# A change to a kernel

A Trainium2 kernel in raw Bass. Each change is traced through the code before it is run; then its result is given, and at the end why.

## The inputs

From the reference program:

~~~python
D_MODEL = 1024
BATCH = 1
SEQ = 1024
DEPTH = 2
DEC_BATCH = 8
DEC_SEQ = 4
PAST_LEN = 1024
PAGE_SIZE = 128
MIX_WIDTH = D_MODEL
M_HEADS = 4
M_DV = (MIX_WIDTH // 2) // M_HEADS
M_DK = M_DV // 2
M_WIDTH = M_HEADS * M_DV
M_CHUNK = 64
GATE_CAP = 15.0
A_HEADS = 4
A_NOPE = 128
A_ROPE = 64
A_DV = (MIX_WIDTH - M_WIDTH) // A_HEADS
A_WIDTH = A_HEADS * A_DV
Q_RANK = 384
KV_RANK = 256
LAT_DIM = KV_RANK + A_ROPE
ROPE_THETA = 10000.0
Q_BLOCK = 128
D_FF = 2816
CONV_W = 3
PLE_DIM = 256
EPS = 1e-6
IN_SIZES = (M_HEADS * M_DK, M_HEADS * M_DK, M_WIDTH, M_WIDTH, M_HEADS, M_HEADS, Q_RANK, KV_RANK, A_ROPE)
kernel_name = 'hymba_mlstm_mla_convffn_step'
~~~

The reference program's inputs, by name, type and shape:

~~~text
x_prompt: float32 [1, 1024, 1024]
x_sample: float32 [8, 4, 1024]
p_prompt: float32 [2, 1, 1024, 256]
p_sample: float32 [2, 8, 4, 256]
cache_mla: float32 [2, 80, 128, 320]
state_mlstm_C: float32 [2, 8, 4, 64, 128]
state_mlstm_n: float32 [2, 8, 4, 64]
state_mlstm_m: float32 [2, 8, 4]
state_ffn_conv: float32 [2, 8, 2, 5632]
page_table: int32 [8, 8]
norm_mix: float32 [2, 1024]
w_in: float32 [2, 1024, 2248]
m_gate_bias: float32 [2, 2, 4]
m_norm: float32 [2, 4, 128]
mla_q_norm: float32 [2, 384]
mla_w_uq: float32 [2, 384, 768]
mla_kv_norm: float32 [2, 256]
mla_w_uk: float32 [2, 256, 4, 128]
mla_w_uv: float32 [2, 256, 4, 128]
w_out: float32 [2, 1024, 1024]
norm_ffn: float32 [2, 1024]
ffn_w_up: float32 [2, 1024, 5632]
ffn_conv: float32 [2, 3, 5632]
ffn_conv_b: float32 [2, 5632]
ffn_w_down: float32 [2, 2816, 1024]
ple_norm: float32 [2, 1024]
ple_w_gate: float32 [2, 1024, 1024]
ple_w_proj: float32 [2, 256, 1024]
final_norm: float32 [1024]
~~~

## The kernel

This version passes the check below. Parts that the changes do not touch are left out, as marked.

~~~python
import contextlib
from contextlib import ExitStack
import numpy as np
import concourse.bass as bass
from concourse import mybir
F32 = mybir.dt.float32
F32R = mybir.dt.float32r
I32 = mybir.dt.int32
ALU = mybir.AluOpType
ACT = mybir.ActivationFunctionType
AXX = mybir.AxisListType.X
P = 128
D_MODEL, SEQ, DEPTH = 1024, 1024, 2
DEC_BATCH, DEC_SEQ, PAGE, N_PAGES = 8, 4, 128, 8
M_HEADS, M_DK, M_DV = 4, 64, 128
A_HEADS, A_NOPE, A_ROPE, A_DV = 4, 128, 64, 128
Q_RANK, KV_RANK = 384, 256
D_FF, CONV_W, PLE_DIM = 2816, 3, 256
EPS, GATE_CAP, ROPE_THETA = 1e-6, 15.0, 10000.0
KX = D_MODEL // P
NS = DEC_BATCH * DEC_SEQ
NT = SEQ + NS
NC = 3
CH = NT // NC
TT = SEQ // P + 1
NTP = TT * P
JW = 2048
FT = D_FF // P
# ... lines 29 to 40 left out
V_MIX, V_FFN, V_PLE, V_MN, V_QN, V_KVN, V_GB = 0, 8, 16, 24, 28, 31, 33
V_CW = 35
V_CB = V_CW + 2 * FT * CONV_W
V_N = V_CB + 2 * FT
class Phase:
    def __init__(self, nc, names):
        self.nc, self.stack = nc, ExitStack()
        self.by_name = {}
        for name, count in names.items():
            got = [self.stack.enter_context(nc.semaphore(f"{name}_{i}")) for i in range(count)]
            self.by_name[name] = got if count > 1 else got[0]
        self.all = [s for g in self.by_name.values() for s in (g if isinstance(g, list) else [g])]
# ... lines 53 to 60 left out
def phase(nc, **names):
    ph = Phase(nc, names)
    with nc.Block() as block:
        yield ph, block
    ph.close()
class Chain:
    def __init__(self, eng, sem, base=0):
        self.eng, self.sem, self.base, self.n = eng, sem, base, 0
# ... lines 69 to 72 left out
RING = dict(stage_loaded=2, hi_made=1, lo_made=1)
class WeightRing:
    def __init__(self, nc, st, ph, name, slots=2):
        self.ph = ph
        self.stage = st.enter_context(nc.sbuf_tensor(f"{name}_weight_stage", [P, slots, JW], F32))
        self.parts = st.enter_context(nc.sbuf_tensor(f"{name}_weight_parts", [P, slots, 2, JW], F32R))
    def load(self, sp, j, src, width, slot=None, half=None, free=None):
        slot = j % 2 if slot is None else slot
        if free is None:
            free = j >= 2
        if free:
            sp.wait_ge(self.ph["lo_made"], j - 1)
        sp.dma_start(self.stage[:, slot, 0:width], src).then_inc(self.ph["stage_loaded"][slot], 16)
    def hi(self, act, j, width, used=None, slot=None, half=None, dst=None):
        slot = j % 2 if slot is None else slot
        half = j // 2 if half is None else half
        act.wait_ge(self.ph["stage_loaded"][slot], (half + 1) * 16)
        if used is not None:
            act.wait_ge(*used)
        dst = self.parts[:, slot] if dst is None else dst
        act.activation(dst[:, 0, 0:width], self.stage[:, slot, 0:width], ACT.Copy).then_inc(self.ph["hi_made"], 1)
    def lo(self, dve, j, width, slot=None, dst=None):
        slot = j % 2 if slot is None else slot
        dve.wait_ge(self.ph["hi_made"], j + 1)
        dst = self.parts[:, slot] if dst is None else dst
        dve.tensor_tensor(dst[:, 1, 0:width], self.stage[:, slot, 0:width], dst[:, 0, 0:width].bitcast(F32),
                          ALU.subtract).then_inc(self.ph["lo_made"], 1)
# ... lines 100 to 103 left out
class Core:
    def __init__(self, op):
        self.const_in = op["const_in"]
        self.cos_sin = op["cos_sin"]
        self.reset_rows = op["reset_rows"]
        self.x_in = op["x_in"]
        self.p_in = op["p_in"]
        self.vec_in = op["vec_in"]
        self.final_in = op["final_in"]
        self.w_in = op["w_in"]
        self.w_uq = op["w_uq"]
        self.w_ukv = op["w_ukv"]
        self.w_ukT = op["w_ukT"]
        self.w_out = op["w_out"]
        self.w_up = op["w_up"]
        self.w_down = op["w_down"]
        self.w_gate = op["w_gate"]
        self.w_proj = op["w_proj"]
        self.cache = op["cache"]
        self.page_table = op["page_table"]
        self.state_in = op["state_in"]
        self.m_in = op["m_in"]
        self.conv_in = op["conv_in"]
        self.y_out = op["y_out"]
        self.lat_out = op["lat_out"]
        self.state_p_out = op["state_p_out"]
        self.state_s_out = op["state_s_out"]
        self.m_out = op["m_out"]
        self.conv_out = op["conv_out"]
def ds1(i):
# ... lines 134 to 167 stand in the diff
        self.ph, self.core = ph, core
        self.sq = st.enter_context(nc.sbuf_tensor(f"{name}_squares", [P, 2, CH], F32))
    def square(self, act, X, g):
# ... lines 171 to 173 left out
        dst = self.core.norm[:, chunk(c)] if t == 0 else self.sq[:, g % 2, :]
# ... lines 175 to 183 left out
def first_squares(nc, core):
    with ExitStack() as st:
        X = st.enter_context(nc.sbuf_tensor("x_first", [P, KX, NT], F32))
        ph, block = st.enter_context(phase(nc, **SQUARES, x_loaded=KX, x_stored=KX))
# ... lines 188 to 198 left out
        def _(act):
            for g in range(KX * NC):
                if g % NC == 0:
                    act.wait_ge(ph["x_loaded"][g // NC], 16)
                squares.square(act, X, g)
        @block.vector
        def _(dve):
            for g in range(KX * NC):
                squares.add(dve, g)
# ... lines 208 to 221 stand in the diff
        @block.tensor
        def _(pe):
            norm.sums(pe)
        @block.scalar
        def _(act):
            norm.root(act)
        @block.vector
        def _(dve):
# ... lines 230 to 256 stand in the diff
        @block.sync
        def _(sp):
            n_og = 0
# ... lines 260 to 272 left out
            for j in range(2, FMJ + TMJ):
                weights(j)
                if j - 2 < FMJ:
# ... lines 276 to 282 stand in the diff
            for i in range(2):
                sp.wait_ge(ph["og_stored"][i], 16 * 6)
        @block.gpsimd
        def _(pool):
            pool.memset(vTM[:, :, :, M_DV:M_DV + 1], 1.0).then_inc(ph["ones_made"], 1)
# ... lines 288 to 320 stand in the diff
                    act.wait_ge(ph["mm_done"], g + 1)
# ... lines 322 to 373 stand in the diff
                                x = [H[:, i, k, chunk(c)] for i in range(2)]
                                mm = product3(pe, ps[:, g % NB, 0:CH], w, x, k == 0, k == KX - 1)
                            else:
                                w = [W[:, i, k * 256:(k + 1) * 256] for i in range(2)]
                                at = t * P if t < TT - 1 else NT - P
# ... lines 379 to 387 left out
        ph, block = st.enter_context(phase(nc, loaded=1, act_done=1, dve_done=1, tr_done=1, zeroed=1,
                                           m_ready=1, m_stored=1))
        ps = core.psum
# ... lines 391 to 468 left out
        def sb(name, shape):
            return st.enter_context(nc.sbuf_tensor(name, shape, F32))
# ... lines 471 to 479 left out
        ph, block = st.enter_context(phase(
            nc, zeroed=1, bcast_done=1, kT_done=1, s_done=1, num_done=1, upd_done=1, kT_made=1,
            dm_made=1, decay_made=1, qa_made=1, sd_made=1, kw_made=1, den_step=1, h_made=1,
            state_made=1, sq_step=1, stored=1))
        ps = core.psum
# ... lines 485 to 623 left out
        def sb(name, shape):
            return st.enter_context(nc.sbuf_tensor(name, shape, F32))
# ... lines 626 to 637 left out
        ph, block = st.enter_context(phase(nc, loaded=1, bcast_done=1, kT_done=1, s_done=1, num_done=1,
                                           upd_done=1, kT_made=1, step=1, decay_made=1, kwb_made=1,
                                           state_made=1, sq_step=1, stored=1))
        ps = core.psum
# ... lines 642 to 749 left out
        og = st.enter_context(nc.sbuf_tensor("og_all", [P, 4, NT], F32))
        rt = st.enter_context(nc.sbuf_tensor("h_rms", [P, 2, 4 * TT], F32))
        ph, block = st.enter_context(phase(nc, loaded=1, rt_made=1, rs_step=1, hn_made=1, tr_done=1,
                                           cat_made=1))
        ps = core.psum
# ... lines 755 to 793 left out
def mla_queries(nc, core, cq, ckv, kr, cqp, latp, qn, qr):
    l = core.l
    with ExitStack() as st:
        sq = st.enter_context(nc.sbuf_tensor("mla_sq", [P, 2, NTP], F32))
# ... lines 798 to 800 left out
        ph, block = st.enter_context(phase(
            nc, **RING, pad=1, cs_loaded=1, sq_made=1, sq_used=1, rt_made=1, rs_made=1, rb_done=1,
            scaled=1, ahi_made=1, alo_made=1, mm_done=1, bank_free=1, rot_done=1, rope_step=1, ropec=1, roped=1,
            lat_stored=1))
        ring = WeightRing(nc, st, ph, "mla_queries")
        ps = core.psum
        W = 3 * 256
        NB = 3
# ... lines 809 to 898 left out
            def low(i):
                src, _, dst, k = tiles[i]
                dve.wait_ge(ph["ahi_made"], i + 1)
                dve.tensor_tensor(dst[:, 1, k, :], src, dst[:, 0, k, :].bitcast(F32), ALU.subtract)\
                   .then_inc(ph["alo_made"], 1)
# ... lines 904 to 936 left out
def load_pages(sp, core, b, dst, loaded, part=slice(0, PW)):
# ... lines 938 to 940 left out
        src = core.cache[ds1(core.l), ds1(page), :, part].rearrange("l g p n -> (l g p) n")
# ... lines 942 to 945 left out
        ph, block = st.enter_context(phase(nc, **RING, mm_done=1, kn_made=1, vt_made=1))
        ring = WeightRing(nc, st, ph, "mla_expand", slots=1)
        ps = core.psum
# ... lines 949 to 994 left out
        ph, block = st.enter_context(phase(
            nc, s_done=1, masked=1, max_step=1, neg_made=1,
            exp_done=1, rec_step=1, p_made=1, tr_done=1, pt_made=1, o_done=1, o_used=1, pages_loaded=1))
        ps = core.psum
        QT = SEQ // P
        blocks = [(h, i) for h in range(A_HEADS) for i in range(QT)]
        groups = [[(n, j0, min(j0 + 4, i + 1)) for j0 in range(0, i + 1, 4)] for n, (h, i) in enumerate(blocks)]
# ... lines 1002 to 1108 left out
        def sb(name, shape, dt=F32):
            return st.enter_context(nc.sbuf_tensor(name, shape, dt))
# ... lines 1111 to 1124 left out
        ph, block = st.enter_context(phase(
            nc, w_loaded=1, pages_loaded=5, latents_loaded=3, zeroed=1, ql_done=1, q_made=1,
            new_done=1, new_made=1, s_done=1, stepd=1, exp_done=1, tr_done=1, pt_made=1, o_done=1,
            o_made=1, oT_done=1, oT_made=1, ha_done=1, ha_made=1))
        ps = core.psum
# ... lines 1130 to 1271 left out
    NB = 8
    with ExitStack() as st:
        ph, block = st.enter_context(phase(nc, **RING, **SQUARES, x_loaded=1, chi_made=1, clo_made=1, mm_done=1,
                                           x_made=1))
        squares = Squares(nc, st, ph, core, "out_projection")
        ring = WeightRing(nc, st, ph, "out_projection")
        ps = core.psum
# ... lines 1279 to 1335 left out
US = 2 + SEQ
UW = US + DEC_BATCH * (CONV_W - 1 + DEC_SEQ)
def conv_ffn(nc, core, H, X):
# ... lines 1339 to 1341 left out
    UP_G, DOWN_G = 2 * NC, KX * NC
    STEP_G = 2 * UP_G + DOWN_G
    with ExitStack() as st:
        def sb(name, shape, dt=F32):
            return st.enter_context(nc.sbuf_tensor(name, shape, dt))
        gp = sb("g_parts", [P, 2, 2, NT], F32R)
        u = sb("u_padded", [P, 2, UW])
        t = sb("conv_sum", [P, 2, NT])
        hist = sb("conv_history", [P, 2 * FT, DEC_BATCH, CONV_W - 1])
# ... lines 1351 to 1361 stand in the diff
            return row[:, US:UW].rearrange("p (b n) -> p b n", b=DEC_BATCH)
        def tokens(row):
            return row[:, SEQ:NT].rearrange("p (b n) -> p b n", b=DEC_BATCH)
# ... lines 1365 to 1373 left out
        def _(sp):
            sp.dma_start(hist[:], core.conv_in[ds1(l)].rearrange("l p f b n -> (l p) f b n"))\
              .then_inc(ph["hist_loaded"], 16)
            def load(j, slot, kind, f, free):
                w = core.w_up if kind == "up" else core.w_down
                ring.load(sp, j, w[ds1(l), ds1(f)].rearrange("l f p n -> (l f p) n"), JW, slot=slot, free=free)
# ... lines 1380 to 1390 left out
        def _(pool):
            for q in range(2):
                pool.memset(u[:, q, 0:CONV_W - 1], 0.0).then_inc(ph["zeroed"], 1)
            def tails(f):
                pool.wait_ge(ph["u_free"], f * UP_G + UP_G)
                for q in range(2):
                    at = ds1(f + q * FT)
# ... lines 1398 to 1400 left out
                op.then_inc(ph["tail_made"], 1)
            tails(0)
            tails(1)
            with pool.Fori(0, BODIES) as m:
                for i in range(4):
                    tails(m * 4 + 2 + i)
# ... lines 1407 to 1472 stand in the diff
                            dve.wait_ge(ph["conv_step"], base + 2)
                        dve.scalar_tensor_tensor(t[:, q, 0:SEQ], row[:, tap:tap + SEQ], w, t[:, q, 0:SEQ],
                                                 ALU.mult, ALU.add).then_inc(ph["conv_step"], 1)
                        dve.scalar_tensor_tensor(tokens(t[:, q]), samples(row)[:, :, tap:tap + DEC_SEQ], w,
                                                 tokens(t[:, q]), ALU.mult, ALU.add)\
                           .then_inc(ph["conv_step"], 1)
                dve.wait_ge(ph["silu_made"], f + 1)
                dve.wait_ge(ph["conv_step"], f * 8 + 8)
                dve.tensor_tensor(t[:, 1, :], t[:, 0, :], t[:, 1, :], ALU.mult).then_inc(ph["g_made"], 1)
# ... lines 1482 to 1485 left out
            def add_down(g, last=False):
                for k in range(KX):
                    for c in range(NC):
                        n = k * NC + c
                        dve.wait_ge(ph["mm_done"], g + n + 1)
                        dve.tensor_tensor(X[:, k, chunk(c)], X[:, k, chunk(c)], ps[:, (6 + n) % 8, 0:CH],
                                          ALU.add).then_inc(ph["x_made"], 1)
                        if last and n >= 2:
                            squares.add(dve, n - 2)
                if last:
# ... lines 1496 to 1529 stand in the diff
        def _(pe):
            def up(j, slot, f, down=None):
                pe.wait_ge(ph["lo_made"], j + 1)
                for q in range(2):
                    for c in range(NC):
                        pe.wait_ge(ph["u_free"], f * UP_G + (NC * q + c + 1 - UP_G))
# ... lines 1536 to 1543 left out
            def down(j, slot, i, before):
                pe.wait_ge(ph["lo_made"], j + 1)
                pe.wait_ge(ph["glo_made"], i * 2 + 2)
                for t_ in range(KX):
                    for c in range(NC):
# ... lines 1549 to 1553 left out
                        for k in range(2):
                            o = k * D_MODEL + t_ * P
                            w = [ring.parts[:, slot, i_, o:o + P] for i_ in range(2)]
                            mm = product3(pe, ps[:, (6 + n) % 8, 0:CH], w,
                                          [gp[:, i_, k, chunk(c)] for i_ in range(2)], k == 0, k == 1)
# ... lines 1559 to 1565 stand in the diff
                    (ja, _, fa, _), (jb, _, i, _), (jc, _, fc, _) = body(m)[s:s + 3]
                    up(ja, s % 2, fa)
                    down(jb, (s + 1) % 2, i, fa)
                    up(jc, s % 2, fc, down=i)
            down(3 * STEPS - 1, 0, STEPS - 1, FT - 1)
def layer_embedding(nc, core, H, X):
    l = core.l
    with ExitStack() as st:
        def sb(name, shape, dt=F32):
            return st.enter_context(nc.sbuf_tensor(name, shape, dt))
        wp = sb("proj_parts", [P, 2, JW], F32R)
        pp = sb("p_parts", [P, 2, 2, NT], F32R)
# ... lines 1578 to 1593 stand in the diff
                sp.dma_start(core.x_dram[:, k, :], X[:, k, :]).then_inc(ph["x_stored"], 16)
            sp.wait_ge(ph["x_stored"], 16 * KX)
# ... lines 1596 to 1617 stand in the diff
            act.wait_ge(ph["x_made"], KX * NC)
# ... lines 1619 to 1646 stand in the diff
                    dve.tensor_tensor(X[:, k, chunk(c)], X[:, k, chunk(c)], sg[:, g % 2, :], ALU.add)\
                       .then_inc(ph["x_made"], 1)
                    if g >= 2:
# ... lines 1650 to 1653 left out
        def _(pe):
            norm.sums(pe)
            def projection(g):
                t, c = g // NC, g % NC
                for k in range(2):
                    o = k * D_MODEL + t * P
                    w = [wp[:, q, o:o + P] for q in range(2)]
# ... lines 1661 to 1676 stand in the diff
                    w = [ring.parts[:, j % 2, q, o:o + P] for q in range(2)]
                    mm = product3(pe, ps[:, g % 4, 0:CH], w, [H[:, q, k, chunk(c)] for q in range(2)],
                                  k == 0, k == KX - 1)
                mm.then_inc(ph["mm_done"], 1)
                projection(g)
def load_phase(nc, pairs):
    with phase(nc, copied=1) as (ph, block):
# ... lines 1684 to 1688 left out
def build_program(nc, operands, n_pool):
    core = Core(operands)
    core.n_pool = n_pool
    core.x_dram = nc.dram_tensor("x_residual", (P, KX, NT), F32).ap()
    core.og_dram = nc.dram_tensor("out_gate", (P, 4, NT), F32).ap()
    with ExitStack() as whole:
        def keep(stack, name, shape, dt=F32, side=None):
            return stack.enter_context(nc.sbuf_tensor(name, shape, dt, side=side))
        core.psum = whole.enter_context(nc.psum_tensor("psum", [P, 8, 512], F32))
        core.const = keep(whole, "constants", [P, C_N])
        core.vec = keep(whole, "vectors", [P, V_N])
        core.norm = keep(whole, "norm", [P, NT])
        final = keep(whole, "final_gain", [P, KX])
        core.page_ids = keep(whole, "page_ids", [1, DEC_BATCH * N_PAGES], I32)
        core.ident = core.const[:, C_ID:C_ID + P]
        core.ones = core.const[:, C_ONE:C_ONE + P]
        core.one_col = core.const[:, C_ONE:C_ONE + 1]
        core.eps = core.const[:, C_EPS:C_EPS + 1]
# ... lines 1707 to 1709 left out
        with nc.Fori(0, DEPTH) as l:
# ... lines 1711 to 1713 left out
            with ExitStack() as mix:
                ckv = keep(mix, "ckv", [P, 2, NT])
                kr = keep(mix, "k_rope", [P, NT])
                latent = ExitStack()
                cq = keep(latent, "cq", [P, 3, NT])
                with ExitStack() as st:
                    H = keep(st, "h_parts", [P, 2, KX, NT], F32R, side="right")
# ... lines 1721 to 1799 left out
def tiles(w, width):
    L, K, N = w.shape
# ... lines 1802 to 1808 left out
def kernel(**inputs):
# ... lines 1810 to 1812 left out
    L = DEPTH
# ... lines 1814 to 1834 left out
    vec = np.zeros((L, P, V_N), np.float32)
    for at, name in ((V_MIX, "norm_mix"), (V_FFN, "norm_ffn"), (V_PLE, "ple_norm"), (V_QN, "mla_q_norm"),
                     (V_KVN, "mla_kv_norm")):
# ... lines 1838 to 1855 left out
    conv = w["state_ffn_conv"].reshape(L, DEC_BATCH, CONV_W - 1, 2 * FT, P).transpose(0, 4, 3, 1, 2)
# ... lines 1857 to 1864 left out
        "w_gate": tiles(w["ple_w_gate"], 256), "w_proj": tiles(w["ple_w_proj"], D_MODEL)[:, 0],
# ... lines 1866 to 1905 left out
~~~

## The check

Each version is built for the chip and then run in the instruction-level simulator with its race detector on. The run must end, and the outputs must be finite and agree with the reference within bounds. A version can fail by a data race, a semaphore race, a deadlock, NaN or inf, wrong values, a read of memory that it has not written, or a refusal by the build. The simulator fills memory that was never written with NaN and refuses most reads of bytes that still belong to an earlier tile.

## Change 1, to the kernel above

~~~diff
--- before.py
+++ after.py
@@ -134,34 +134,36 @@
     return bass.ds(i, 1)
 def chunk(c):
     return slice(c * CH, (c + 1) * CH)
-NORM = dict(sum_made=1, rt_made=1, rb_made=1, hf_made=1, nhi_made=1, nlo_made=1)
+NORM = dict(sum_made=1, rt_made=1, rb_made=1, nhi_made=1, nlo_made=1)
 class Norm:
-    def __init__(self, ph, core, source, scaled_to, gain, out=None):
-        self.ph, self.core, self.source, self.scaled_to = ph, core, source, scaled_to
-        self.gain, self.out = gain, out
+    ORDER = (2, 0, 1)
+    def __init__(self, ph, core, source, gain, out=None, banks=(6, 7, 5)):
+        self.ph, self.core, self.source = ph, core, source
+        self.gain, self.out, self.banks = gain, out, banks
     def sums(self, pe):
-        for c in range(NC):
-            mm = pe.matmul(self.core.psum[:, c, 0:CH], self.core.ones, self.core.norm[:, chunk(c)],
-                           start=True, stop=True)
-        mm.then_inc(self.ph["sum_made"], 1)
+        for c in self.ORDER:
+            pe.matmul(self.core.psum[:, self.banks[c], 0:CH], self.core.ones, self.core.norm[:, chunk(c)],
+                      start=True, stop=True).then_inc(self.ph["sum_made"], 1)
     def root(self, act):
-        act.wait_ge(self.ph["sum_made"], 1)
-        act.activation(self.core.norm[:].rearrange("p (c n) -> p c n", c=NC), self.core.psum[:, 0:NC, 0:CH],
-                       ACT.Sqrt, bias=self.core.eps, scale=1.0 / D_MODEL).then_inc(self.ph["rt_made"], 1)
+        for n, c in enumerate(self.ORDER):
+            act.wait_ge(self.ph["sum_made"], n + 1)
+            act.activation(self.core.norm[:, chunk(c)], self.core.psum[:, self.banks[c], 0:CH],
+                           ACT.Sqrt, bias=self.core.eps, scale=1.0 / D_MODEL).then_inc(self.ph["rt_made"], 1)
     def inverse(self, dve):
-        dve.wait_ge(self.ph["rt_made"], 1)
+        dve.wait_ge(self.ph["rt_made"], NC)
         dve.reciprocal(self.core.norm[:], self.core.norm[:]).then_inc(self.ph["rb_made"], 1)
         dve.wait_ge(self.ph["rb_made"], 1)
-    def scale(self, dve, k):
-        dve.scalar_tensor_tensor(self.scaled_to(k), self.source(k), self.gain[:, k:k + 1], self.core.norm[:],
-                                 ALU.mult, ALU.mult).then_inc(self.ph["hf_made"], 1)
+    def scale(self, dve, k, done):
+        dve.scalar_tensor_tensor(self.source(k), self.source(k), self.gain[:, k:k + 1], self.core.norm[:],
+                                 ALU.mult, ALU.mult).then_inc(done, 1)
     def high(self, act, k):
-        act.wait_ge(self.ph["hf_made"], k + 1)
-        act.activation(self.out[:, 0, k, :], self.scaled_to(k), ACT.Copy).then_inc(self.ph["nhi_made"], 1)
+        act.activation(self.out[:, 0, k, :], self.source(k), ACT.Copy, scale=self.gain[:, k:k + 1])\
+           .then_inc(self.ph["nhi_made"], 1)
     def low(self, dve, k):
         dve.wait_ge(self.ph["nhi_made"], k + 1)
-        dve.tensor_tensor(self.out[:, 1, k, :], self.scaled_to(k), self.out[:, 0, k, :].bitcast(F32),
-                          ALU.subtract).then_inc(self.ph["nlo_made"], 1)
+        dve.scalar_tensor_tensor(self.out[:, 1, k, :], self.source(k), self.gain[:, k:k + 1],
+                                 self.out[:, 0, k, :].bitcast(F32), ALU.mult, ALU.subtract)\
+           .then_inc(self.ph["nlo_made"], 1)
 SQUARES = dict(sq_made=1, sq_used=1)
 class Squares:
     def __init__(self, nc, st, ph, core, name):
@@ -208,14 +210,14 @@
 def final_norm(nc, core, gain):
     with ExitStack() as st:
         X = st.enter_context(nc.sbuf_tensor("x_last", [P, KX, NT], F32))
-        ph, block = st.enter_context(phase(nc, **NORM, x_loaded=KX, y_stored=KX))
-        norm = Norm(ph, core, lambda k: X[:, k, :], lambda k: X[:, k, :], gain)
+        ph, block = st.enter_context(phase(nc, **NORM, x_loaded=KX, y_made=1, y_stored=KX))
+        norm = Norm(ph, core, lambda k: X[:, k, :], gain)
         @block.sync
         def _(sp):
             for k in range(KX):
                 sp.dma_start(X[:, k, :], core.x_dram[:, k, :]).then_inc(ph["x_loaded"][k], 16)
             for k in range(KX):
-                sp.wait_ge(ph["hf_made"], k + 1)
+                sp.wait_ge(ph["y_made"], k + 1)
                 sp.dma_start(core.y_out[:, k, :], X[:, k, :]).then_inc(ph["y_stored"][k], 16)
             for k in range(KX):
                 sp.wait_ge(ph["y_stored"][k], 16)
@@ -230,27 +232,30 @@
             norm.inverse(dve)
             for k in range(KX):
                 dve.wait_ge(ph["x_loaded"][k], 16)
-                norm.scale(dve, k)
-def first_job(pe, ph, ps, W, H, split, groups=2 * NC):
+                norm.scale(dve, k, ph["y_made"])
+def first_job(pe, ph, ps, W, H, split, groups=2 * NC, rooted=None):
     for k in range(KX):
         pe.wait_ge(split, k + 1)
         for g in range(groups):
+            if rooted is not None and k == 0 and g == 2 * NC - 1:
+                pe.wait_ge(rooted, 1)
             o = k * 256 + g // NC * P
             mm = product3(pe, ps[:, g, 0:CH], [W[:, i, o:o + P] for i in range(2)],
                           [H[:, i, k, chunk(g % NC)] for i in range(2)], k == 0, k == KX - 1)
             if k == KX - 1:
                 mm.then_inc(ph["mm_done"], 1)
 def in_projection(nc, core, l, H, qT, kTM, vTM, gates, cq, ckv, kr):
-    NB = 8
+    NB = 7
     FMJ, TMJ = 6, 3
     XS = 3
     with ExitStack() as st:
         xs = st.enter_context(nc.sbuf_tensor("x_tiles", [P, XS, NT], F32))
         og = xs[:, 0:2, 0:CH]
-        ph, block = st.enter_context(phase(nc, **RING, **NORM, mm_done=1, bank_free=1,
+        columns_ = st.enter_context(nc.sbuf_tensor("norm_columns", [P, 2, TT], F32))
+        ph, block = st.enter_context(phase(nc, **RING, **NORM, mm_done=1, scaled=1, bank_free=1, gated=1,
+                                           columns_done=1, columns_made=1,
                                            og_stored=2, ones_made=1, x_loaded=XS))
-        norm = Norm(ph, core, lambda k: xs[:, k % XS, :], lambda k: xs[:, k % XS, :],
-                    core.vec[:, V_MIX:V_MIX + KX], H)
+        norm = Norm(ph, core, lambda k: xs[:, k % XS, :], core.vec[:, V_MIX:V_MIX + KX], H)
         ring = WeightRing(nc, st, ph, "in_projection")
         ps = core.psum
         OM = range(2, 6)
@@ -276,7 +281,7 @@
                     for t in (2 * (j - 2), 2 * (j - 2) + 1):
                         if t in OM:
                             for c in range(NC):
-                                sp.wait_ge(ph["bank_free"], 3 * t + c + 1)
+                                sp.wait_ge(ph["gated"], n_og + 1)
                                 sp.dma_start(core.og_dram[:, t - 2, chunk(c)], og[:, n_og % 2, :])\
                                   .then_inc(ph["og_stored"][n_og % 2], 16)
                                 n_og += 1
@@ -288,33 +293,19 @@
             pool.wait_ge(ph["ones_made"], 1)
         @block.scalar
         def _(act):
-            n_og = 0
-            def evacuate(j):
-                nonlocal n_og
-                for t in (2 * j, 2 * j + 1):
-                    for c in range(NC):
-                        g = 3 * t + c
-                        act.wait_ge(ph["mm_done"], g + 1)
-                        src = ps[:, g % NB, 0:CH]
-                        if t in OM:
-                            if n_og >= 2:
-                                act.wait_ge(ph["og_stored"][n_og % 2], 16 * (n_og // 2))
-                            act.activation(og[:, n_og % 2, :], src, ACT.Sigmoid).then_inc(ph["bank_free"], 1)
-                            n_og += 1
-                            continue
-                        if t < 2:
-                            dst = qT[:, t, chunk(c)]
-                        elif t < 9:
-                            dst = cq[:, t - 6, chunk(c)]
-                        elif t < 11:
-                            dst = ckv[:, t - 9, chunk(c)]
-                        else:
-                            act.activation(gates[0:4, 0, chunk(c)], src[64:68], ACT.Copy)
-                            act.activation(gates[0:4, 1, chunk(c)], src[96:100], ACT.Copy)
-                            act.activation(kr[64:128, chunk(c)], src[0:64], ACT.Copy)
-                            act.activation(kr[0:64, chunk(c)], src[0:64], ACT.Copy).then_inc(ph["bank_free"], 1)
-                            continue
-                        act.activation(dst, src, ACT.Copy).then_inc(ph["bank_free"], 1)
+            def gate(t):
+                for c in range(NC):
+                    n = NC * (t - OM[0]) + c
+                    act.wait_ge(ph["scaled"], NC * t + c + 1)
+                    act.activation(og[:, n % 2, :], og[:, n % 2, :], ACT.Sigmoid).then_inc(ph["gated"], 1)
+            def rows_out():
+                for c in range(NC):
+                    act.wait_ge(ph["scaled"], NC * 11 + c + 1)
+                    src = og[:, c % 2, :]
+                    act.activation(gates[0:4, 0, chunk(c)], src[64:68], ACT.Copy)
+                    act.activation(gates[0:4, 1, chunk(c)], src[96:100], ACT.Copy)
+                    act.activation(kr[64:128, chunk(c)], src[0:64], ACT.Copy)
+                    act.activation(kr[0:64, chunk(c)], src[0:64], ACT.Copy).then_inc(ph["gated"], 1)
             def evacuate_tm(j):
                 for c in range(TT):
                     g = 36 + TT * j + c
@@ -322,52 +313,96 @@
                     to, fro = (slice(0, P), slice(0, P)) if c < TT - 1 else (slice(0, NS), slice(P - NS, P))
                     src = ps[fro, g % NB, 0:256]
                     if j == 0:
-                        act.activation(kTM[to, c, :], src, ACT.Copy, scale=M_DK ** -0.5)\
+                        act.activation(kTM[to, c, :], src, ACT.Copy, scale=columns_[fro, 1, c:c + 1])\
                            .then_inc(ph["bank_free"], 1)
                     else:
                         act.activation(vTM[to, c, 2 * j - 2:2 * j, 0:M_DV],
-                                       src.rearrange("p (h n) -> p h n", h=2), ACT.Copy)\
+                                       src.rearrange("p (h n) -> p h n", h=2), ACT.Copy,
+                                       scale=columns_[fro, 0, c:c + 1])\
                            .then_inc(ph["bank_free"], 1)
             norm.root(act)
-            ring.hi(act, 0, JW)
             for k in range(KX):
+                act.wait_ge(ph["x_loaded"][k % XS], 16 * (k // XS + 1))
                 norm.high(act, k)
-                if k == 2:
+                if k == 0:
+                    ring.hi(act, 0, JW)
+                if k == 3:
                     ring.hi(act, 1, JW)
             for j in range(FMJ + TMJ):
                 if 1 <= j < FMJ + TMJ - 1:
                     done = 6 * min(j, FMJ) + TT * max(j - FMJ, 0)
                     ring.hi(act, j + 1, JW, (ph["mm_done"], done))
-                if j < FMJ:
-                    evacuate(j)
-                else:
+                if j == 1:
+                    act.wait_ge(ph["columns_done"], 1)
+                    act.activation(columns_[:, 0, :], ps[:, 7, 0:TT], ACT.Copy)
+                    act.activation(columns_[:, 1, :], ps[:, 7, 0:TT], ACT.Copy, scale=M_DK ** -0.5)\
+                       .then_inc(ph["columns_made"], 1)
+                if j in (1, 2):
+                    gate(2 * j)
+                    gate(2 * j + 1)
+                elif j == FMJ - 1:
+                    rows_out()
+                elif j >= FMJ:
+                    if j == FMJ:
+                        act.wait_ge(ph["columns_made"], 1)
                     evacuate_tm(j - FMJ)
         @block.vector
         def _(dve):
-            norm.inverse(dve)
+            def scaled(t):
+                for c in range(NC):
+                    g = NC * t + c
+                    dve.wait_ge(ph["mm_done"], g + 1)
+                    if t < 2:
+                        dst = qT[:, t, chunk(c)]
+                    elif t < 6:
+                        n = NC * (t - OM[0]) + c
+                        if n >= 2:
+                            dve.wait_ge(ph["og_stored"][n % 2], 16 * (n // 2))
+                        dst = og[:, n % 2, :]
+                    elif t < 9:
+                        dst = cq[:, t - 6, chunk(c)]
+                    elif t < 11:
+                        dst = ckv[:, t - 9, chunk(c)]
+                    else:
+                        dve.wait_ge(*((ph["gated"], 12 + c - 1) if c >= 2 else (ph["og_stored"][c % 2], 16 * 6)))
+                        dst = og[:, c % 2, :]
+                    dve.tensor_tensor(dst, ps[:, g % NB, 0:CH], core.norm[:, chunk(c)], ALU.mult)\
+                       .then_inc(ph["scaled"], 1)
             for k in range(KX):
-                dve.wait_ge(ph["x_loaded"][k % XS], 16 * (k // XS + 1))
-                norm.scale(dve, k)
                 if k == 0:
+                    norm.low(dve, 0)
                     ring.lo(dve, 0, JW)
                 else:
-                    norm.low(dve, k - 1)
-            norm.low(dve, KX - 1)
-            for j in range(1, FMJ + TMJ):
+                    norm.low(dve, k)
+                if k == 4:
+                    norm.inverse(dve)
+            for j in range(FMJ):
+                ring.lo(dve, j + 1, JW)
+                scaled(2 * j)
+                scaled(2 * j + 1)
+            for j in range(FMJ + 1, FMJ + TMJ):
                 ring.lo(dve, j, JW)
         @block.tensor
         def _(pe):
             norm.sums(pe)
             pe.wait_ge(ph["lo_made"], 1)
-            first_job(pe, ph, ps, ring.parts[:, 0], H, ph["nlo_made"])
+            first_job(pe, ph, ps, ring.parts[:, 0], H, ph["nlo_made"], rooted=ph["rt_made"])
+            pe.wait_ge(ph["rb_made"], 1)
+            for c in range(TT):
+                at = c * P if c < TT - 1 else NT - P
+                mm = pe.matmul(ps[:, 7, c:c + 1], core.norm[0:1, at:at + P], core.ones[0:1, 0:1],
+                               start=True, stop=True)
+            mm.then_inc(ph["columns_done"], 1)
             g = 2 * NC
             for j in range(1, FMJ + TMJ):
                 pe.wait_ge(ph["lo_made"], j + 1)
                 W = ring.parts[:, j % 2]
                 for t in range(2 if j < FMJ else TT):
                     for c in range(NC if j < FMJ else 1):
-                        if g >= NB:
-                            pe.wait_ge(ph["bank_free"], g - NB + 1)
+                        if NB <= g < NB + 36:
+                            pe.wait_ge(ph["scaled"], g - NB + 1)
+                        elif g >= NB + 36:
+                            pe.wait_ge(ph["bank_free"], g - NB - 36 + 1)
                         for k in range(KX):
                             if j < FMJ:
                                 w = [W[:, i, k * 256 + t * P:k * 256 + (t + 1) * P] for i in range(2)]
@@ -1351,11 +1386,12 @@
         tail = sb("conv_tail", [P, 2 * FT, DEC_BATCH + 1, CONV_W - 1])
         token = sb("start_token", [P, 1])
         ph, block = st.enter_context(phase(
-            nc, **RING, **NORM, **SQUARES, hist_loaded=1, zeroed=1, mm_done=1, u_free=1, x_made=1, conv_step=1,
+            nc, **RING, **NORM, **SQUARES, hist_loaded=1, hist_set=1, zeroed=1, mm_done=1, u_free=1, x_made=1,
+            conv_set=1, conv_step=1,
             tail_made=1, silu_made=1, g_made=1, ghi_made=1, glo_made=1, tail_stored=1))
         ring = WeightRing(nc, st, ph, "conv_ffn")
         squares = Squares(nc, st, ph, core, "conv_ffn")
-        norm = Norm(ph, core, lambda k: X[:, k, :], lambda k: t[:, k % 2, :], core.vec[:, V_FFN:V_FFN + KX], H)
+        norm = Norm(ph, core, lambda k: X[:, k, :], core.vec[:, V_FFN:V_FFN + KX], H)
         ps = core.psum
         vec = core.vec
         def samples(row):
@@ -1407,66 +1443,87 @@
         @block.scalar
         def _(act):
             act.wait_ge(ph["hist_loaded"], 16)
-            def evacuate(f, g, first=False):
+            def history(f, first=False):
                 if not first:
                     act.wait_ge(ph["tail_made"], f)
+                    act.wait_ge(ph["conv_step"], f * 8)
+                for q in range(2):
+                    act.activation(samples(u[:, q])[:, :, 0:CONV_W - 1],
+                                   hist[:, ds1(f + q * FT)].rearrange("p f b n -> p (f b) n"),
+                                   ACT.Copy).then_inc(ph["hist_set"], 1)
+            def last_tap(f, first=False):
+                if not first:
                     act.wait_ge(ph["glo_made"], f)
                 for q in range(2):
                     tile = f + q * FT
-                    act.activation(samples(u[:, q])[:, :, 0:CONV_W - 1],
-                                   hist[:, ds1(tile)].rearrange("p f b n -> p (f b) n"), ACT.Copy)
+                    act.wait_ge(ph["u_free"], f * UP_G + NC * (q + 1))
                     w2 = vec[:, ds1(tile * CONV_W + V_CW + CONV_W - 1)]
                     bias = vec[:, ds1(tile + V_CB)]
-                    for c in range(NC):
-                        act.wait_ge(ph["mm_done"], g + NC * q + c + 1)
-                        src = ps[:, NC * q + c, 0:CH]
-                        n = CH if c < NC - 1 else SEQ - 2 * CH
-                        act.activation(u[:, q, 2 + c * CH:2 + c * CH + n], src[:, 0:n], ACT.Copy)
-                        if c == NC - 1:
-                            act.activation(samples(u[:, q])[:, :, CONV_W - 1:],
-                                           src[:, n:CH].rearrange("p (b n) -> p b n", b=DEC_BATCH), ACT.Copy)
-                        op = act.activation(t[:, q, chunk(c)], src, ACT.Identity, bias=bias, scale=w2)
-                        op.then_inc(ph["u_free"], 1)
-                act.wait_ge(ph["conv_step"], f * 8 + 4)
-                act.activation(t[:, 0, :], t[:, 0, :], ACT.Silu).then_inc(ph["silu_made"], 1)
+                    act.activation(t[:, q, 0:SEQ], u[:, q, 2:US], ACT.Identity, bias=bias, scale=w2)
+                    act.activation(tokens(t[:, q]), samples(u[:, q])[:, :, CONV_W - 1:], ACT.Identity, bias=bias,
+                                   scale=w2).then_inc(ph["conv_set"], 1)
+                    if q == 0:
+                        act.wait_ge(ph["conv_step"], f * 8 + 4)
+                        act.activation(t[:, 0, :], t[:, 0, :], ACT.Silu).then_inc(ph["silu_made"], 1)
             def g_hi(f, slot, down_done=None):
                 act.wait_ge(ph["g_made"], f + 1)
                 if down_done is not None:
                     act.wait_ge(ph["mm_done"], down_done)
                 act.activation(gp[:, 0, slot, :], t[:, 1, :], ACT.Copy).then_inc(ph["ghi_made"], 1)
             norm.root(act)
-            ring.hi(act, 0, JW)
             for k in range(KX):
                 norm.high(act, k)
-                if k == 2:
+                if k == 0:
+                    ring.hi(act, 0, JW)
+                if k == 3:
                     ring.hi(act, 1, JW)
-            evacuate(0, 0, first=True)
+            history(0, first=True)
+            last_tap(0, first=True)
             g_hi(0, 0)
             ring.hi(act, 2, JW, (ph["mm_done"], UP_G))
-            evacuate(1, UP_G)
+            history(1)
+            last_tap(1)
             g_hi(1, 1)
             with act.Fori(0, BODIES) as m:
                 jobs = body(m)
                 for s in (0, 3):
                     (ja, _, fa, ga), (jb, _, _, gb), (jc, _, fc, gc) = jobs[s:s + 3]
                     ring.hi(act, jb, JW, (ph["mm_done"], ga), slot=(s + 1) % 2, half=m * 3 + 1 + (s + 1) // 2)
-                    evacuate(fa, ga)
+                    history(fa)
+                    last_tap(fa)
                     ring.hi(act, jc, JW, (ph["mm_done"], gb), slot=s % 2, half=m * 3 + 1 + (s + 2) // 2)
                     g_hi(fa, 0, gc)
                     ring.hi(act, jc + 1, JW, (ph["mm_done"], gc), slot=(s + 1) % 2,
                             half=m * 3 + 1 + (s + 3) // 2)
-                    evacuate(fc, gc)
+                    history(fc)
+                    last_tap(fc)
                     g_hi(fc, 1)
             for n in range(KX * NC):
                 act.wait_ge(ph["x_made"], (STEPS - 1) * DOWN_G + 1 + n + 1)
                 squares.square(act, X, n)
         @block.vector
         def _(dve):
-            def conv(f):
+            def rows_in(g, q):
+                for c in range(NC):
+                    dve.wait_ge(ph["mm_done"], g + NC * q + c + 1)
+                    src, rs = ps[:, NC * q + c, 0:CH], core.norm[:, chunk(c)]
+                    n = CH if c < NC - 1 else SEQ - 2 * CH
+                    op = dve.tensor_tensor(u[:, q, 2 + c * CH:2 + c * CH + n], src[:, 0:n], rs[:, 0:n], ALU.mult)
+                    if c == NC - 1:
+                        op = dve.tensor_tensor(samples(u[:, q])[:, :, CONV_W - 1:],
+                                               src[:, n:CH].rearrange("p (b n) -> p b n", b=DEC_BATCH),
+                                               rs[:, n:CH].rearrange("p (b n) -> p b n", b=DEC_BATCH), ALU.mult)
+                    op.then_inc(ph["u_free"], 1)
+            def conv(f, g, first=False):
+                if not first:
+                    dve.wait_ge(ph["tail_made"], f)
                 for q in range(2):
+                    rows_in(g, q)
                     tile = f + q * FT
                     row, base = u[:, q], f * 8 + 4 * q
+                    dve.wait_ge(ph["hist_set"], f * 2 + q + 1)
                     dve.wait_ge(ph["u_free"], f * UP_G + NC * (q + 1))
+                    dve.wait_ge(ph["conv_set"], f * 2 + q + 1)
                     for i, tap in enumerate((1, 0)):
                         w = vec[:, ds1(tile * CONV_W + V_CW + tap)]
                         if i:
@@ -1496,34 +1553,30 @@
                     squares.add(dve, KX * NC - 2)
                     squares.add(dve, KX * NC - 1)
             dve.memset(token[:], 0.0).then_inc(ph["x_made"], 1)
-            norm.inverse(dve)
             for k in range(KX):
-                if k >= 2:
-                    dve.wait_ge(ph["nlo_made"], k - 1)
-                norm.scale(dve, k)
+                norm.low(dve, k)
                 if k == 0:
                     ring.lo(dve, 0, JW)
-                else:
-                    norm.low(dve, k - 1)
-            norm.low(dve, KX - 1)
+                if k == 4:
+                    norm.inverse(dve)
             ring.lo(dve, 1, JW)
             dve.wait_ge(ph["zeroed"], 2)
-            conv(0)
+            conv(0, 0, first=True)
             g_lo(0, 0)
             ring.lo(dve, 2, JW)
-            conv(1)
+            conv(1, UP_G)
             g_lo(1, 1)
             with dve.Fori(0, BODIES) as m:
                 jobs = body(m)
                 for s in (0, 3):
                     (ja, _, fa, ga), (jb, _, _, gb), (jc, _, fc, gc) = jobs[s:s + 3]
                     ring.lo(dve, jb, JW, slot=(s + 1) % 2)
-                    conv(fa)
+                    conv(fa, ga)
                     ring.lo(dve, jc, JW, slot=s % 2)
                     add_down(gb)
                     g_lo(fa, 0)
                     ring.lo(dve, jc + 1, JW, slot=(s + 1) % 2)
-                    conv(fc)
+                    conv(fc, gc)
                     g_lo(fc, 1)
             add_down(LAST_G, last=True)
         @block.tensor
@@ -1559,7 +1612,7 @@
                         mm.then_inc(ph["mm_done"], 1)
             norm.sums(pe)
             pe.wait_ge(ph["lo_made"], 1)
-            first_job(pe, ph, ps, ring.parts[:, 0], H, ph["nlo_made"])
+            first_job(pe, ph, ps, ring.parts[:, 0], H, ph["nlo_made"], rooted=ph["rt_made"])
             up(1, 1, 1)
             with pe.Fori(0, BODIES) as m:
                 for s in (0, 3):
@@ -1578,16 +1631,17 @@
         pf = sb("p_in", [P, 2, NT])
         sg = sb("gate_sigmoid", [P, 2, CH])
         ph, block = st.enter_context(phase(nc, **RING, **NORM, **SQUARES, p_loaded=1, phi_made=1, plo_made=1,
-                                           mm_done=1, sg_made=1, prod_made=1, x_made=1, x_stored=1))
+                                           mm_done=1, scaled=1, sg_made=1, prod_made=1, x_made=1, x_stored=1))
         ring = WeightRing(nc, st, ph, "layer_embedding")
         squares = Squares(nc, st, ph, core, "layer_embedding")
-        norm = Norm(ph, core, lambda k: X[:, k, :], lambda k: pf[:, k % 2, :], core.vec[:, V_PLE:V_PLE + KX], H)
+        norm = Norm(ph, core, lambda k: X[:, k, :], core.vec[:, V_PLE:V_PLE + KX], H, banks=(4, 5, 6))
         ps = core.psum
         @block.sync
         def _(sp):
+            ring.load(sp, 0, core.w_gate[ds1(l), 0].rearrange("l p n -> (l p) n"), JW)
+            ring.load(sp, 1, core.w_proj[ds1(l)].rearrange("l p n -> (l p) n"), JW)
             sp.dma_start(pf[:], core.p_in[ds1(l)].rearrange("l p k n -> (l p) k n")).then_inc(ph["p_loaded"], 16)
-            ring.load(sp, 0, core.w_proj[ds1(l)].rearrange("l p n -> (l p) n"), JW)
-            for j in range(1, 5):
+            for j in range(2, 5):
                 ring.load(sp, j, core.w_gate[ds1(l), j - 1].rearrange("l p n -> (l p) n"), JW)
             for k in range(KX):
                 sp.wait_ge(ph["x_made"], (k + 1) * NC)
@@ -1596,22 +1650,23 @@
         @block.scalar
         def _(act):
             norm.root(act)
-            act.wait_ge(ph["p_loaded"], 16)
-            act.activation(pp[:, 0], pf[:], ACT.Copy).then_inc(ph["phi_made"], 1)
-            ring.hi(act, 0, JW, dst=wp)
-            ring.hi(act, 1, JW)
             for k in range(KX):
                 norm.high(act, k)
-            ring.hi(act, 2, JW)
+                if k == 0:
+                    ring.hi(act, 0, JW)
+                if k == 3:
+                    ring.hi(act, 1, JW, dst=wp)
+                if k == 4:
+                    act.wait_ge(ph["p_loaded"], 16)
+                    act.activation(pp[:, 0], pf[:], ACT.Copy).then_inc(ph["phi_made"], 1)
+            ring.hi(act, 2, JW, dst=ring.parts[:, 1])
             for j in range(4):
                 if j and j + 2 < 5:
-                    ring.hi(act, j + 2, JW, (ph["mm_done"], 12 * j))
+                    ring.hi(act, j + 2, JW, (ph["mm_done"], 12 * j), dst=ring.parts[:, (j + 1) % 2])
                 for i in range(6):
                     g = 6 * j + i
-                    act.wait_ge(ph["mm_done"], 2 * g + 2 if g >= 4 else 4 + g + 1)
-                    if g >= 2:
-                        act.wait_ge(ph["x_made"], g - 1)
-                    act.activation(sg[:, g % 2, :], ps[:, g % 4, 0:CH], ACT.Sigmoid).then_inc(ph["sg_made"], 1)
+                    act.wait_ge(ph["scaled"], g + 1)
+                    act.activation(sg[:, g % 2, :], sg[:, g % 2, :], ACT.Sigmoid).then_inc(ph["sg_made"], 1)
                     if g:
                         act.wait_ge(ph["x_made"], g)
                         squares.square(act, X, g - 1)
@@ -1619,28 +1674,33 @@
             squares.square(act, X, KX * NC - 1)
         @block.vector
         def _(dve):
-            norm.inverse(dve)
+            def scaled(g):
+                if g >= 2:
+                    dve.wait_ge(ph["x_made"], g - 1)
+                dve.wait_ge(ph["mm_done"], g + 1 if g < 4 else 2 * g + 1)
+                dve.tensor_tensor(sg[:, g % 2, :], ps[:, g % 4, 0:CH], core.norm[:, chunk(g % NC)], ALU.mult)\
+                   .then_inc(ph["scaled"], 1)
+            for k in range(KX):
+                norm.low(dve, k)
+                if k == 0:
+                    ring.lo(dve, 0, JW)
+                if k == 3:
+                    norm.inverse(dve)
+            ring.lo(dve, 1, JW, dst=wp)
             dve.wait_ge(ph["phi_made"], 1)
             dve.tensor_tensor(pp[:, 1], pf[:], pp[:, 0].bitcast(F32), ALU.subtract).then_inc(ph["plo_made"], 1)
-            ring.lo(dve, 0, JW, dst=wp)
-            dve.wait_ge(ph["plo_made"], 1)
-            for k in range(KX):
-                if k >= 2:
-                    dve.wait_ge(ph["nlo_made"], k - 1)
-                norm.scale(dve, k)
-                if k == 0:
-                    ring.lo(dve, 1, JW)
-                else:
-                    norm.low(dve, k - 1)
-            norm.low(dve, KX - 1)
-            ring.lo(dve, 2, JW)
+            ring.lo(dve, 2, JW, dst=ring.parts[:, 1])
+            scaled(0)
             for j in range(4):
                 if j and j + 2 < 5:
-                    ring.lo(dve, j + 2, JW)
+                    ring.lo(dve, j + 2, JW, dst=ring.parts[:, (j + 1) % 2])
                 for i in range(6):
                     g = 6 * j + i
                     k, c = g // NC, g % NC
+                    if g + 1 < KX * NC:
+                        scaled(g + 1)
                     dve.wait_ge(ph["sg_made"], g + 1)
+                    dve.wait_ge(ph["mm_done"], 4 + g + 1 if g < 4 else 2 * g + 2)
                     dve.tensor_tensor(sg[:, g % 2, :], sg[:, g % 2, :], ps[:, 4 + g % 4, 0:CH], ALU.mult)\
                        .then_inc(ph["prod_made"], 1)
                     dve.wait_ge(ph["prod_made"], g + 1)
@@ -1661,16 +1721,17 @@
                     mm = product3(pe, ps[:, 4 + g % 4, 0:CH], w, [pp[:, q, k, chunk(c)] for q in range(2)],
                                   k == 0, k == 1)
                 mm.then_inc(ph["mm_done"], 1)
+            pe.wait_ge(ph["lo_made"], 1)
+            first_job(pe, ph, ps, ring.parts[:, 0], H, ph["nlo_made"], groups=4)
+            pe.wait_ge(ph["rt_made"], NC)
             pe.wait_ge(ph["plo_made"], 1)
-            pe.wait_ge(ph["lo_made"], 1)
+            pe.wait_ge(ph["lo_made"], 2)
             for g in range(4):
                 projection(g)
-            pe.wait_ge(ph["lo_made"], 2)
-            first_job(pe, ph, ps, ring.parts[:, 1], H, ph["nlo_made"], groups=4)
             for g in range(4, KX * NC):
-                j, t, c = g // 6 + 1, g // NC, g % NC
+                j, t, c = g // 6, g // NC, g % NC
                 if g % 6 == 0:
-                    pe.wait_ge(ph["lo_made"], j + 1)
+                    pe.wait_ge(ph["lo_made"], j + 2)
                 pe.wait_ge(ph["x_made"], g - 3)
                 for k in range(KX):
                     o = k * 256 + (t % 2) * P
~~~

### Trace

1. Hunks in order.
- `Norm`: `hf_made` goes. Sums go to banks 6,7,5 in order c=2,0,1, one `sum_made` each, and root runs per chunk. `high`/`low` split x·gain, and 1/rms stays in `core.norm`.
- `final_norm`: scales in place and counts `y_made`.
- `first_job`: a `rooted` wait before bank 5.
- `in_projection`: NB 8→7, `columns_`, `scaled`, `gated`. DVE evacuates the feature-major groups multiplied by `core.norm`, ACT the token-major ones with a column scale.
- `conv_ffn`: DVE fills `u` multiplied by `core.norm`, ACT writes history and last tap, with new `hist_set`, `conv_set`.
- `layer_embedding`: gate weights are job 0, projection job 1; banks (4,5,6); `scaled` multiplies gate sums by `core.norm`.

2. `Norm` banks. The PE writes bank 5 (c=2), then 6, then 7. Root n waits `sum_made` n+1, so each read follows its own matmul, and ACT overwrites only the chunk already summed. The first job fills banks 0 to 5, and its group 5 waits `rt_made` 1, the root of bank 5. The PE may write bank 6 while ACT reads bank 5. The Trainium skill's PSUM page ties a collision to a shared bank and quadrant, so these do not collide.

3. `final_norm`. `norm.scale(dve, k, ph["y_made"])` increments once per k and `sp` waits k+1. `inverse` waits `rt_made` 3. The store follows the in-place scale.

4. `in_projection`, operands. `high(k)` follows `x_loaded[k % 3]` at 16·(k//3+1): 16 for k=0, 48 for k=7 in slot 1. `low(k)` waits `nhi_made` k+1. Whether the refill waits on `nlo_made` is left out. At k=0 ACT does high(0), hi(0); DVE does low(0), lo(0), so there is no cycle. `inverse` at k=4 needs only the three roots.

5. `og` shares bytes with `xs` slots 0 and 1. Its first write, t=2, waits `mm_done` 7, which needs `nlo_made` 8, so the tiles have been read. For n=2 it waits `og_stored[0]` ≥16, for n=11 `og_stored[1]` ≥80. `sp` stores after `gated` n+1. For t=11, c=0 and c=1 wait 96 on the two semaphores, and c=2 waits `gated` 13, the end of `rows_out` c=0. The counts agree with six stores per slot.

6. Banks and columns. At g=7 the PE waits `scaled` 1; at g=42, `scaled` 36; at g=43, `bank_free` 1. Bank 7 serves only the columns, after `rb_made`, hence after all roots. The nine matmuls write columns 0 to 8. For c=8, at=928, so partitions 96:128 are tokens 1024 to 1055, as `fro` expects. K=1, M=128, N=1 is within the array. ACT reads `columns_` after `columns_made`.

7. `conv_ffn`. For f=0: `history` writes the history columns; `rows_in` q=0 gives `u_free` 3; `last_tap` q=0 gives `conv_set` 1; DVE does four `conv_step` increments; ACT waits 4 and applies Silu while DVE fills q=1; `u_free` 6 releases `last_tap` q=1. No cycle appears. For f=1, `history` waits `tail_made` 1 and `conv_step` 8, and DVE has passed `conv_set` 2, so nothing still reads `u`. `t` is protected by `glo_made` f. PE bank reuse waits on `u_free`, incremented by the last read of each group.

8. Does `core.norm` live long enough in `conv_ffn`? It is now read until the last `rows_in`. `squares.square` writes it for t == 0: `dst = self.core.norm[:, chunk(c)] if t == 0`. Those squares wait `x_made` values that only `add_down(LAST_G, last=True)` produces, after the last conv on DVE. The last conv's g_made chain has also completed through glo into the down matmuls. Ordered here.

9. `layer_embedding`, weights and counts. Job 0 goes to parts[0], job 1 to `wp`, job 2 to parts[1], job 3 to parts[0] after `mm_done` 12, job 4 to parts[1] after 24. The PE reads parts[j%2] after `lo_made` j+2. `mm_done` runs 1–4 gates, 5–8 projections, then 2g+1 and 2g+2. At g=5 DVE's `scaled(6)` waits 13; the PE's g=6 needs `lo_made` 3, already given. No cycle.

10. The same lifetime question here. Formerly the inverse was consumed by `norm.scale` before any gate. Now `scaled(g)` reads `core.norm[:, chunk(g % NC)]` for all 24 groups. ACT, in the iteration for g=1, does `act.wait_ge(ph["x_made"], g)` with value 1 and then `squares.square(act, X, g - 1)`, group 0. That is t == 0, so its destination is `core.norm` chunk 0. DVE reads chunk 0 again in `scaled(3)`, called at loop g=2.

11. Can anything order that write and that read? Before `scaled(3)` DVE waits `x_made` 2, its own increment, `mm_done` 4, long reached, and at g=1 `sg_made` 2, which ACT gives at sigmoid(1), before square(0). The next signal that could follow square(0) is `sg_made` 3, waited after `scaled(3)`; the add guarded by `if g >= 2:` also comes later in that iteration. In the other direction, square(0) needs only `x_made` 1, given before `scaled(3)`. Nothing orders the two: ACT writes chunk 0 while DVE may read it.

12. The values suffer as well. `scaled(6)` comes after sg_made 5, and sigmoid(4) follows square(0) on ACT's FIFO queue, so chunk 0 holds squares rather than 1/rms. The gates would be wrong but finite. Chunks 1 and 2 go the same way with `scaled(4)` and `scaled(5)`.

13. Ranking. The unordered pair of step 11 is met at group 3 of the first layer's embedding, ahead of any output comparison, and exists on every schedule. Wrong values would be the second symptom. No earlier hunk shows an open fault. The forecast is a data race on `core.norm` between ACT's square and DVE's `scaled`.

Verdict before the run: it fails with a data race (chance of passing: 4 in 100).

### Result

The version failed with a data race.

~~~text
RaceCondition: Single-core race (core 0)
READ(norm) without proper synchronization with prior op WRITE(norm) which is Activation instruction #628, but this READ is only synchronized with Activation instructions through #627.
Prior Instruction I-11487 : ACT Activation wait:S[x_made_0]>=1 out=[dt.float32@norm_set:[[1056, 128], [1, 352]]] in=[dt.float32@x_set:[[8448, 128], [1, 352]], 0, 1, 0] func=ActivationFunctionType.Square  update:S[sq_made_0]++1
Current Instruction I-11651 : DVE TensorTensor wait:S[mm_done_0]>=4 out=[dt.float32@gate_sigmoid_set+352:[[704, 128], [1, 352]]] in=[dt.float32@psum_set+1536:[[4096, 128], [1, 352]], dt.float32@norm_set:[[1056, 128], [1, 352]]] op=AluOpType.mult  update:S[scaled_0]++1
~~~

## Trying a fix

Steps 10 and 11 found it: #628, `Square` after `x_made` 1, writes `norm` chunk 0; the DVE read after `mm_done` 4, into `gate_sigmoid_set+352`, is `scaled(3)`. 1/rms needs its own bytes for all 24 groups; `pf` is free after `plo_made`.

~~~diff
--- before.py
+++ after.py
@@ -150,7 +150,8 @@
             act.activation(self.core.norm[:, chunk(c)], self.core.psum[:, self.banks[c], 0:CH],
                            ACT.Sqrt, bias=self.core.eps, scale=1.0 / D_MODEL).then_inc(self.ph["rt_made"], 1)
-    def inverse(self, dve):
+    def inverse(self, dve, to=None):
         dve.wait_ge(self.ph["rt_made"], NC)
-        dve.reciprocal(self.core.norm[:], self.core.norm[:]).then_inc(self.ph["rb_made"], 1)
+        to = self.core.norm[:] if to is None else to
+        dve.reciprocal(to, self.core.norm[:]).then_inc(self.ph["rb_made"], 1)
         dve.wait_ge(self.ph["rb_made"], 1)
     def scale(self, dve, k, done):
@@ -1679,5 +1680,5 @@
                     dve.wait_ge(ph["x_made"], g - 1)
                 dve.wait_ge(ph["mm_done"], g + 1 if g < 4 else 2 * g + 1)
-                dve.tensor_tensor(sg[:, g % 2, :], ps[:, g % 4, 0:CH], core.norm[:, chunk(g % NC)], ALU.mult)\
+                dve.tensor_tensor(sg[:, g % 2, :], ps[:, g % 4, 0:CH], pf[:, 0, chunk(g % NC)], ALU.mult)\
                    .then_inc(ph["scaled"], 1)
             for k in range(KX):
@@ -1685,9 +1686,9 @@
                 if k == 0:
                     ring.lo(dve, 0, JW)
-                if k == 3:
-                    norm.inverse(dve)
             ring.lo(dve, 1, JW, dst=wp)
             dve.wait_ge(ph["phi_made"], 1)
             dve.tensor_tensor(pp[:, 1], pf[:], pp[:, 0].bitcast(F32), ALU.subtract).then_inc(ph["plo_made"], 1)
+            dve.wait_ge(ph["plo_made"], 1)
+            norm.inverse(dve, pf[:, 0, :])
             ring.lo(dve, 2, JW, dst=ring.parts[:, 1])
             scaled(0)
~~~

`scaled` now reads `pf`, which no square writes. The reciprocal follows `phi_made` and `plo_made`, so both readers of `pf` have ended, and its `rb_made` wait precedes every `x_made`, so square(0) also follows the read of `core.norm`. No memory is added, and no increment changes. The risk is a second fault later in `layer_embedding` or in layer two, since the first run stopped here; the counts recounted there agree. Chance of passing: 85 in 100.

The patched version passed the check.

The pass confirms that `scaled` may read 1/rms from `pf` beside the squares; the patched version was not run on a chip. The patch cures the fault: no later square writes those bytes. It gives up an overlap, since `inverse` moves from k=3 to after `plo_made` and can no longer overlap the split of `p_in`. No hunk was tested alone.

## Why change 1 failed

The deciding rule, from the Trainium skill's overview, is that engines run independently unless a semaphore orders them. The earlier kernel was protected because `norm.scale` consumed every 1/rms before `nlo_made` 8, which the gates' `mm_done` counts, `x_made` and so any square require. A chip would be harmed: by `scaled(6)` the code orders the overwrite of chunk 0 before the read, so the gates would be wrong.

The trace in hindsight. Steps 10 and 11 decided it, naming the exact pair, group and chunk that the message prints.

Step 11 holds in the order of DVE's waits: `sg_made` 3 is the next wait that covers square(0), and the square's own `sq_made` likely belongs to the add behind `if g >= 2:`, which the step also places after `scaled(3)`.

Three sentences elsewhere are loose. In step 1, banks 6, 7, 5 belong to c=0, 1, 2; in the order c=2, 0, 1 the banks are 5, 6, 7, as step 2 says. In step 6, bank 7 does not serve only the columns: it first holds the sum of c=1, which the root reads before `rb_made`. In step 12, `scaled(4)` and `scaled(5)` are unordered with the squares of chunks 1 and 2, as `scaled(3)` is with chunk 0; the reads that surely follow those overwrites are `scaled(7)` and `scaled(8)`.

Step 12's wrong values are real and were hidden by the race stop. The patched version lacks them, because 1/rms sits in `pf[:, 0]`.

Step 4 left the `xs` refill open, its lines being left out. The patch touches neither the in-projection nor the body of `conv_ffn`, and `inverse` without its new argument does what it did, so the pass settles that doubt and steps 5 to 8, for the simulator only.

To carry over. When a change keeps a buffer's value live for longer, list every later writer of that buffer inside the extended span, helper classes included, and find the wait, or an explicit drain, that holds each one behind the last read.
